# A change to a kernel

A Trainium2 kernel in raw Bass. Each change is traced through the code before it is run; then its result is given, and at the end why.

## The inputs

From the reference program:

~~~python
D_MODEL = 1024
BATCH = 1
SEQ = 256
DEPTH = 2
CHUNK = 64
N_MIXERS = 2
N_HEADS = 16
HEAD_DIM = D_MODEL // N_HEADS
IDX_HEADS = 8
IDX_DIM = 64
TOPK_MAX = 256
Q_BLOCK = 128
ATTN_SPLITS = (D_MODEL, 2 * D_MODEL, 3 * D_MODEL,
               3 * D_MODEL + IDX_HEADS * IDX_DIM,
               3 * D_MODEL + IDX_HEADS * IDX_DIM + IDX_DIM)
ATTN_PROJ = 3 * D_MODEL + IDX_HEADS * IDX_DIM + IDX_DIM + IDX_HEADS
SSM_WIDTH = D_MODEL
SSM_GROUP = 16
SSM_GROUPS = SSM_WIDTH // SSM_GROUP
SSM_STATE = 64
SSM_GROUP_BLOCK = 16
D_FF = 2816
CONV_WIDTH = 3
EPS = 1e-6
kernel_name = 'hybrid_dsa_s5_convffn_adaln'
_drawn_inputs = setup_inputs
def setup_inputs(seed: int = 0) -> dict:
    key = jax.random.key(seed)
    ks = jax.random.split(key, 24)
    f32 = jnp.float32
    n_attn = (DEPTH + 1) // 2
    n_ssm = DEPTH // 2
    G, P, GS = SSM_GROUPS, SSM_STATE, SSM_GROUP
    def nrm(k, shape, std):
        return std * jax.random.normal(k, shape, f32)
    lam_im_base = math.pi * jnp.arange(P, dtype=f32)
    return {
        'x': nrm(ks[0], (BATCH, SEQ, D_MODEL), 1.0),
        'c': nrm(ks[1], (BATCH, D_MODEL), 1.0),
        'mod_w': nrm(ks[2], (DEPTH, D_MODEL, 6 * D_MODEL), 0.5 * D_MODEL ** -0.5),
        'mod_b': nrm(ks[3], (DEPTH, 6 * D_MODEL), 0.02),
        'norm_mix_g': 1.0 + nrm(ks[4], (DEPTH, D_MODEL), 0.02),
        'norm_ffn_g': 1.0 + nrm(ks[5], (DEPTH, D_MODEL), 0.02),
        'attn_w_in': nrm(ks[6], (n_attn, D_MODEL, ATTN_PROJ), D_MODEL ** -0.5),
        'attn_w_out': nrm(ks[7], (n_attn, D_MODEL, D_MODEL), D_MODEL ** -0.5),
        'ssm_w_in': nrm(ks[8], (n_ssm, D_MODEL, SSM_WIDTH), D_MODEL ** -0.5),
        'ssm_lam_re': -0.5 + nrm(ks[9], (n_ssm, G, P), 0.01),
        'ssm_lam_im': lam_im_base + nrm(ks[10], (n_ssm, G, P), 0.01),
        'ssm_log_dt': jax.random.uniform(ks[11], (n_ssm, G), f32,
                                         minval=math.log(1e-3), maxval=math.log(1e-1)),
        'ssm_b_re': nrm(ks[12], (n_ssm, G, P, GS), (2.0 * GS) ** -0.5),
        'ssm_b_im': nrm(ks[13], (n_ssm, G, P, GS), (2.0 * GS) ** -0.5),
        'ssm_c_re': nrm(ks[14], (n_ssm, G, GS, P), 0.5),
        'ssm_c_im': nrm(ks[15], (n_ssm, G, GS, P), 0.5),
        'ssm_d': nrm(ks[16], (n_ssm, G, GS), 1.0),
        'ssm_w_glu': nrm(ks[17], (n_ssm, SSM_WIDTH, 2 * D_MODEL), SSM_WIDTH ** -0.5),
        'ffn_w_up': nrm(ks[18], (DEPTH, D_MODEL, 2 * D_FF), D_MODEL ** -0.5),
        'ffn_conv_w': nrm(ks[19], (DEPTH, CONV_WIDTH, 2 * D_FF), CONV_WIDTH ** -0.5),
        'ffn_conv_b': nrm(ks[20], (DEPTH, 2 * D_FF), 0.02),
        'ffn_w_down': nrm(ks[21], (DEPTH, D_FF, D_MODEL), D_FF ** -0.5),
        'final_g': 1.0 + nrm(ks[22], (D_MODEL,), 0.02),
    }
def setup_inputs(seed=0):
    import zlib
    import numpy as np
    out = dict(_drawn_inputs(seed))
    spreads = {}
    factors = {'norm_mix_g': 2.717,
     'norm_ffn_g': 6.643,
     'ssm_lam_re': 200.0,
     'ffn_conv_b': 7.192,
     'final_g': 24.568,
     'ssm_lam_im': 64.0,
     'ssm_log_dt': 64.0,
     'ssm_b_re': 64.0,
     'ssm_b_im': 64.0,
     'ssm_c_re': 64.0,
     'ssm_c_im': 64.0}
    for name, (base, spread) in spreads.items():
        noise = np.random.default_rng([zlib.crc32(name.encode()), seed]).standard_normal(out[name].shape)
        drawn = base * np.exp(spread * noise) if base else spread * noise
        out[name] = __import__('jax').numpy.asarray(drawn.astype(out[name].dtype))
    for name, factor in factors.items():
        out[name] = (out[name] * factor).astype(out[name].dtype)
    return out
~~~

## The kernel

This version passes the check below. Parts that the changes do not touch are left out, as marked.

~~~python
from contextlib import ExitStack
import numpy as np
import concourse.bass as bass
from concourse import mybir
from concourse.bass import ds
F32 = mybir.dt.float32
F32R = mybir.dt.float32r
ALU = mybir.AluOpType
ACT = mybir.ActivationFunctionType
AX = mybir.AxisListType
P = 128
D = 1024
KT = D // P
T = 256
HEADS, HD = 16, 64
PAIRS = HEADS // 2
IH = 8
KEEP = T // 4
FF = 2816
FT = FF // P
EPS = 1e-6
RAW, SPL = 6, 3
N_IN = 30
# ... lines 24 to 30 left out
W_SIN = W_FFN0 + N_FFN
# ... lines 32 to 34 left out
S_KI, S_WI, S_QI, S_Q, S_K, S_V = 0, 1, 2, 6, 14, 22
CH = 6 * D // 512
MS = 4
C_PROJ, C_ATT, C_FFN = 4, 6, 14
LCH = 4
NJ = T // LCH
PR = 32
TWO_PI = 6.283185307179586
# ... lines 43 to 48 left out
PRM = ["lr", "li", "ldt", "dt", "th", "mag", "sin", "cos", "are", "aim", "cre", "cim", "rho", "frac",
       "t0", "t1", "t2", "t3"]
PRM_IN = 3
def build(nc, t):
    with ExitStack() as ctx:
        def sb(name, shape, dt=F32):
            return ctx.enter_context(nc.sbuf_tensor(name, shape, dt))
        def sem(name):
            return ctx.enter_context(nc.semaphore(name))
        x = sb("x", [P, KT, T])
        hh = sb("hh", [P, KT, T], F32R)
        hl = sb("hl", [P, KT, T], F32R)
        raw = sb("raw", [P, RAW, 1024])
        whi = sb("whi", [P, SPL, 1024], F32R)
        wlo = sb("wlo", [P, SPL, 1024], F32R)
# ... lines 64 to 70 left out
        ident = sb("ident", [P, P])
        ones = sb("ones", [P, P])
        craw = sb("craw", [P, KT])
        cond = sb("cond", [P, KT, 3])
        picks = sb("picks", [P, 2])
        prm = sb("prm", [P, len(PRM), PR])
        conv = sb("conv", [P, 2, 4, 2 * FT])
        modc = sb("modc", [P, 2 * 48])
        modb = sb("modb", [P, 2 * 48])
        gains = sb("gains", [P, 5, KT])
        amul = sb("amul", [P, 4, KT])
# ... lines 82 to 84 left out
        jrow = sb("jrow", [P, NJ])
        slope = sb("slope", [P, HEADS])
        epsc = sb("epsc", [P, 1])
        idle = sb("idle", [P, 1])
        zrow = sb("zrow", [1, 512], mybir.dt.bfloat16)
        tmp = tmp8[:].rearrange("p (k t) -> p k t", k=KT)
# ... lines 91 to 95 left out
        qkv = carve(cur, N_IN * T).rearrange("p (n t) -> p n t", n=N_IN)
# ... lines 97 to 115 left out
        tab = carve(cur, 4096)
# ... lines 117 to 132 left out
        u = ffn[:].rearrange("p (m j l) -> p m j l", m=KT, l=LCH)
        cb = ffn[:, 0:1024].rearrange("p (a e t) -> p a e t", a=2, e=2)
        sg = ffn[:, 1024:1536].rearrange("p (a t) -> p a t", a=2)
        ab = ffn[:, 1536:2048].rearrange("p (a t) -> p a t", a=2)
        mslot = ([mraw[:, s, :] for s in range(MS)],
# ... lines 138 to 143 stand in the diff
            return prm[:, PRM.index(name), :]
        acc = ctx.enter_context(nc.psum_tensor("acc", [P, 4, 512], F32))
        up = ctx.enter_context(nc.psum_tensor("up", [P, 2, 512], F32))
        gv = ctx.enter_context(nc.psum_tensor("gv", [P, 512], F32))
        misc = ctx.enter_context(nc.psum_tensor("misc", [P, 512], F32))
        diag_ready, rstd_ready = sem("diag_ready"), sem("rstd_ready")
        fold_done = sem("fold_done")
        cond_in = sem("cond_in")
        prm_in = sem("prm_in")
        early_in = sem("early_in")
        small_in = sem("small_in")
        m_early = [sem(f"m_early{j}") for j in range(3 * MS)]
        sum_row, csum = sem("sum_row"), sem("csum")
        x_in = sem("x_in")
        w_loaded = [sem(f"w_loaded{j}") for j in range(RAW)]
# ... lines 159 to 164 stand in the diff
        mod_col = sem("mod_col")
        amul_ready = sem("amul_ready")
        set_up = sem("set_up")
        cond_ready = sem("cond_ready")
        prm_v, prm_a = sem("prm_v"), sem("prm_a")
        x_upd = sem("x_upd")
        sq_ready, ssum, rt_ready, ri_norm, hp_ready = (
            sem("sq_ready"), sem("ssum"), sem("rt_ready"), sem("ri_norm"), sem("hp_ready"))
        act_hi, act_lo = sem("act_hi"), sem("act_lo")
        qkv_ready = sem("qkv_ready")
# ... lines 175 to 188 left out
        st_done, st_ready = sem("st_done"), sem("st_ready")
        tab_arg, tab_ready = sem("tab_arg"), sem("tab_ready")
        u_ready = sem("u_ready")
        v_done, v_read, g_ready, g2_ready, rot_s, h_ready = (
            sem("v_done"), sem("v_read"), sem("g_ready"), sem("g2_ready"), sem("rot_s"), sem("h_ready"))
# ... lines 194 to 201 stand in the diff
            def load_w(n, i=0, free=True):
                if free:
                    sp_.wait_ge(lo_ready, n + RAW * i - RAW + 1)
                sp_.dma_start(raw[:, n % RAW, :], t["w"][n + RAW * i, :, :]).then_inc(w_loaded[n % RAW], 16)
            def load_m(c, i=0):
                for s in range(MS):
# ... lines 208 to 226 stand in the diff
            with sp_.Fori(0, 4) as i:
                for n in range(RAW, 2 * RAW):
                    load_w(n, i)
            for n in range(W_OUT, W_OUT + RAW):
                load_w(n)
            def load_att(c, i=0):
                for s in range(MS):
                    sp_.wait_ge(mod_used, (c - 2 + 2 * i) * MS + s + 1)
                    sp_.dma_start(mslot[c % 2][s], t["mw"][(c + 2 * i) * MS + s, :, :]).then_inc((m_loaded, m_odd)[c % 2][s], 16)
            with sp_.Fori(0, 3) as i:
# ... lines 237 to 249 left out
            first = W_SIN + 3
# ... lines 251 to 261 left out
        def _(pe):
            def three(out, n, cols, xh, xl, first, last, skip=False):
                w_h, w_l = whi[:, n % SPL, cols:cols + P], wlo[:, n % SPL, cols:cols + P]
# ... lines 265 to 267 left out
            def project(out, n, i=0, phase=None):
                pe.wait_ge(lo_ready, n + RAW * i + 1)
                for k in range(KT):
                    if phase is not None:
                        pe.wait_ge(act_lo, KT * phase + k + 1)
                    mm = three(out, n, k * P, hh[:, k, :], hl[:, k, :], k == 0, k == KT - 1)
                mm.then_inc(slot_used, 1)
            def gemv(c, i=0, slots=range(MS)):
# ... lines 276 to 278 left out
                for s in slots:
# ... lines 280 to 292 left out
                    for kk in range(2):
                        k = 2 * s + kk
                        j = k % 4
                        mm = pe.matmul(gv[32 * j:32 * j + 2, :], cond[:, k, 1 - odd:3 - odd],
# ... lines 297 to 299 left out
            def columns(pair, i=0):
                pe.wait_ge(gm_ready, pair + i + 1)
                if pair:
                    pe.wait_ge(mod_col, pair + i)
                for q in range(4):
                    mm = pe.matmul(misc[:, 2 * q:2 * q + 2], gm[:, q * P:(q + 1) * P], picks[:], start=True, stop=True)
                mm.then_inc(cols_done, 1)
            def open_bank(bank):
                pe.matmul(bank, zrow[:, 0:P], zrow[:], start=True, stop=True, skip_group_check=True)
            def part(out, n, tiles, phase):
                pe.wait_ge(lo_ready, n + 1)
                for k in tiles:
                    pe.wait_ge(act_lo, KT * phase + k + 1)
                    mm = three(out, n, k * P, hh[:, k, :], hl[:, k, :], k == 0, k == KT - 1, skip=True)
                    if k == KT - 1:
                        mm.then_inc(slot_used, 1)
            def project_two(outs, n, phase, opened=False, tiles=range(KT)):
                pe.wait_ge(lo_ready, n + 2)
                for k in tiles:
                    pe.wait_ge(act_lo, KT * phase + k + 1)
                    for j in range(2):
                        mm = three(outs[j], n + j, k * P, hh[:, k, :], hl[:, k, :], k == 0 and not opened,
                                   k == KT - 1, skip=True)
# ... lines 323 to 336 stand in the diff
                if meanwhile:
                    meanwhile()
                if n:
                    spread_root(n, spread)
            def spread_root(n, spread):
                for h in range(2):
# ... lines 343 to 366 stand in the diff
            pe.wait_ge(qkv_ready, RAW)
            for qt in range(2):
                mm = pe.transpose(misc[:, qt * P:(qt + 1) * P], qkv[:, S_WI, qt * P:(qt + 1) * P], ident[:])
            mm.then_inc(idx_done, 1)
            for step, (qt, keys) in enumerate(((1, T), (0, P))):
# ... lines 372 to 374 left out
                for h in range(IH):
                    r = HD * (h % 2)
                    mm = pe.matmul(acc[:, h % 4, (h // 4) * T:(h // 4) * T + keys],
                                   qkv[r:r + HD, S_QI + h // 2, qt * P:(qt + 1) * P], qkv[r:r + HD, S_KI, 0:keys],
                                   start=True, stop=True)
                mm.then_inc(idx_done, 1)
            pe.wait_ge(wit_ready, 1)
            columns(C_PROJ // 2)
            with pe.Fori(1, N_IN // RAW) as i:
                for n in range(RAW):
                    pe.wait_ge(qkv_ready, n - 1 + RAW * i)
# ... lines 386 to 388 left out
            def scores(p, a):
# ... lines 390 to 398 left out
                for kt in range(2):
                    mm = pe.transpose(acc[:, 2 * a + kt, 384:512], stage[:, a, 2, kt * P:(kt + 1) * P], ident[:])
                mm.then_inc(s_done, 1)
            def turn(p, a):
                pe.wait_ge(p_ready, 4 * (p + 1))
                pe.wait_ge(act_lo, KT + p)
                for e in range(2):
                    for b, src in ((0, T), (1, 0), (2, P)):
                        mm = pe.transpose(up[:, e, b * P:(b + 1) * P], sp[:, a, e, src:src + P], ident[:])
                mm.then_inc(tr_done, 1)
            def values(p, a):
                pe.wait_ge(tr_out, p + 1)
                pe.wait_ge(v_ready, p + 1)
                for e in range(2):
# ... lines 413 to 416 left out
                    mm = pe.matmul(up[rows, 1, 384:512], v1, pt[:, a, e, 2 * P:3 * P], start=False, stop=True)
# ... lines 418 to 461 left out
            def ffn_phase(layer, base, phase):
# ... lines 463 to 465 left out
                def down_step(par, n, i, s, last=False):
                    pe.wait_ge(lo_ready, n + RAW * i + 1)
                    pe.wait_ge(a_lo, FT * layer + s + 1)
                    for m in range(KT):
                        mm = three(acc[:, m // 2, (m % 2) * T:(m % 2 + 1) * T], n, m * P, ah[:, par, :], al[:, par, :],
# ... lines 471 to 498 left out
            def lag_kernels(mts):
                for mt in mts:
                    for q in range(4):
                        pair = mt * 4 + q
                        for r in range(2):
                            mm = pe.matmul(up[32 * q:32 * q + 32, mt // 4, (mt % 4) * P:(mt % 4 + 1) * P],
# ... lines 505 to 511 left out
            def transpose_b(mt):
# ... lines 513 to 515 left out
                for r, bank in ((0, gv), (1, misc)):
                    for q in range(4):
                        mm = pe.transpose(bank[:, q * P:(q + 1) * P], bpow_r[:, r, (4 * mt + q) * P:(4 * mt + q + 1) * P],
                                          ident[:])
                mm.then_inc(bt_done, 1)
            def stack_u(mt):
                pe.wait_ge(u_ready, mt + 1)
                for q in range(4):
                    for l in range(LCH):
                        mm = pe.matmul(acc[32 * l:32 * l + 32, mt % 2, T + q * NJ:T + (q + 1) * NJ],
                                       ident[:, 32 * q:32 * q + 32], u[:, mt, :, l], start=True, stop=True)
                mm.then_inc(st_done, 1)
            def inject(mt):
# ... lines 529 to 533 left out
                for r in range(2):
                    for q in range(4):
                        c = (4 * mt + q) * P
                        mm = pe.matmul(acc[:, 2 + mt % 2, (2 * q + r) * NJ:(2 * q + r + 1) * NJ],
# ... lines 538 to 548 left out
            def emit(mt):
# ... lines 550 to 553 left out
                for l in range(LCH):
                    for r in range(2):
                        for q in range(4):
                            pair = mt * 4 + q
                            mm = pe.matmul(y[32 * q:32 * q + 32, :, l], cpow[:, (l + 1) % 4, r, pair * 32:pair * 32 + 32],
                                           hst[:, r, q, :], start=False, stop=(l == LCH - 1 and r == 1),
                                           skip_group_check=True)
# ... lines 561 to 582 left out
            for m in range(KT):
                for g in range(2):
                    if m >= 2:
                        pe.wait_ge(glu_s, m - 1)
                    if m == 0 and g == 0:
                        part(acc[:, 2, 0:T], W_GLU + 2, range(2), 4)
                        project_two((acc[:, 0, 0:T], acc[:, 1, 0:T]), W_GLU, 4, tiles=range(KT - 1, KT))
                    elif m == 1 and g == 0:
                        part(acc[:, 2, 0:T], W_GLU + 2, range(2, KT), 4)
                    elif m > 0:
                        project(acc[:, 2 * (m % 2) + g, 0:T], W_GLU + 2 * m + g)
            pe.wait_ge(set_up, 5)
            norm(3, CH, misc[:, T:2 * T])
            ffn_phase(1, W_FFN1, 5)
            norm(4, CH, misc[:, T:2 * T])
# ... lines 598 to 604 stand in the diff
            def row_out(pair, i=0):
                act.wait_ge(mod_used, 2 * MS * (pair + i + 1))
                if pair:
                    act.wait_ge(cols_done, pair + i)
                act.activation(gm[:], gv[:], ACT.Copy).then_inc(gm_ready, 1)
            def load_m(c, i=0):
                for s in range(MS):
                    act.dma_start(mslot[c % 2][s], t["mw"][(c + i) * MS + s, :, :]).then_inc((m_loaded, m_odd)[c % 2][s], 16)
            def square(norm, k):
                if norm == 0:
                    if k % 2 == 0:
                        act.wait_ge(x_in, 64)
                else:
                    act.wait_ge(x_upd, KT * (norm - 1) + k + 1)
# ... lines 619 to 625 stand in the diff
            def fetch_root():
                act.activation(idle[:], epsc[:], ACT.Sqrt)
            def norm_hi(norm, phase, sh):
# ... lines 629 to 657 stand in the diff
                    act.wait_ge(mod_used, MS * (C_PROJ + 1))
                    load_m(C_PROJ + 2)
            for step, keys in enumerate((T, P)):
                act.wait_ge(idx_done, step + 2)
                if step:
                    row_out(C_PROJ // 2)
                    load_m(C_PROJ + 3)
# ... lines 665 to 677 stand in the diff
                    act.activation(sp[:, a, e, 0:T], sp[:, a, e, 0:T], ACT.Exp, bias=nmx[:, a, e:e + 1],
                                   accum_out=rs[:, a, e:e + 1]).then_inc(exp_done, 1)
                    act.activation(sp[:, a, e, T:T + P], sp[:, a, e, T:T + P], ACT.Exp,
                                   bias=nmx[:, a, 2 + e:3 + e], accum_out=rs[:, a, 2 + e:3 + e]).then_inc(exp_done, 1)
            def turned_out(p, a):
                act.wait_ge(tr_done, p + 1)
                act.activation(pt[:, a, :, :], up[:, :, 0:384], ACT.Copy).then_inc(tr_out, 1)
                act.wait_ge(pv_done, p + 1)
                act.activation(hh_f[:, ds(p * T, T)].rearrange("p (b t) -> p b t", b=2), up[:, :, 384:512],
                               ACT.Copy).then_inc(act_hi, 1)
            act.activation(idle[:], epsc[:], ACT.Exp)
# ... lines 689 to 712 left out
            def ffn_phase(layer, base):
                def chain_a(par, s, need):
                    act.wait_ge(slot_used, need)
                    for e in range(2):
                        act.activation(cb[:, par, e, :], up[:, par, e * T:(e + 1) * T], ACT.Identity,
                                       scale=conv[:, layer, 2, ds(s + e * FT, 1)],
                                       bias=conv[:, layer, 3, ds(s + e * FT, 1)]).then_inc(tap, 1)
# ... lines 720 to 825 left out
        def _(dve):
            def split_lo(n, i=0):
                dve.wait_ge(hi_ready, n + RAW * i + 1)
                dve.tensor_tensor(wlo[:, n % SPL, :], raw[:, n % RAW, :], whi[:, n % SPL, :].bitcast(F32),
                                  ALU.subtract).then_inc(lo_ready, 1)
            def col_out(pair, i=0):
                dve.wait_ge(cols_done, pair + i + 1)
                dve.tensor_tensor(modc[:, ds(8 * (pair + i), 8)].rearrange("p (e q) -> p q e", e=2),
                                  misc[:, 0:8].rearrange("p (q e) -> p q e", e=2),
                                  modb[:, ds(8 * (pair + i), 8)].rearrange("p (e q) -> p q e", e=2),
                                  ALU.add).then_inc(mod_col, 1)
            def scale_columns(norm, sc):
                dve.wait_ge(mod_col, (sc + 8) // 8)
                dve.scalar_tensor_tensor(amul[:, norm, :], modc[:, sc:sc + KT], 1.0, gains[:, norm, :],
                                         ALU.add, ALU.mult).then_inc(amul_ready, 1)
            def normalise(norm):
                dve.wait_ge(rt_ready, norm + 1)
                dve.reciprocal(rt[:], rt[:]).then_inc(ri_norm, 1)
                dve.wait_ge(ri_norm, norm + 1)
                for h in range(2):
                    dve.tensor_scalar(diag[:, h, :], ident[:], rt[:, h:h + 1], None, ALU.mult).then_inc(diag_ready, 1)
            def scaled(norm, k, spread=misc[:, T:2 * T]):
                dve.scalar_tensor_tensor(tmp[:, k, :], x[:, k, :], amul[:, norm, k:k + 1], spread,
                                         ALU.mult, ALU.mult).then_inc(hp_ready, 1)
            def low_in(k, phase, sh):
                dve.wait_ge(act_hi, KT * phase + k + 1)
# ... lines 852 to 858 stand in the diff
                for k in range(KT):
                    low_in(k, phase, sh)
                    if k + 2 < KT:
                        scaled(norm, k + 2)
                    if k == 3 and third is not None:
                        split_lo(third)
            dve.memset(gv[:], 0.0).then_inc(set_up, 1)
            dve.memset(zrow[:], 0.0).then_inc(set_up, 1)
            dve.memset(cond[:, :, 0], 0.0).then_inc(set_up, 1)
            dve.memset(cond[:, :, 2], 0.0).then_inc(set_up, 1)
# ... lines 869 to 899 left out
            step(dve.tensor_tensor(pr("t0"), pr("t0"), pr("t1"), ALU.add))
            step(dve.reciprocal(pr("t3"), pr("t0")))
            step(dve.tensor_scalar(pr("t2"), pr("are"), -1.0, None, ALU.add))
            step(dve.tensor_tensor(pr("t0"), pr("t2"), pr("lr"), ALU.mult))
            step(dve.tensor_tensor(pr("t1"), pr("aim"), pr("li"), ALU.mult))
            step(dve.tensor_tensor(pr("t0"), pr("t0"), pr("t1"), ALU.add))
            step(dve.tensor_tensor(pr("cre"), pr("t0"), pr("t3"), ALU.mult))
            step(dve.tensor_tensor(pr("t0"), pr("aim"), pr("lr"), ALU.mult))
            step(dve.tensor_tensor(pr("t1"), pr("t2"), pr("li"), ALU.mult))
# ... lines 909 to 931 stand in the diff
            dve.wait_ge(wit_ready, 1)
            for step, (qt, keys, off) in enumerate(((1, T, 0), (0, P, T))):
                dve.wait_ge(idx_relu, step + 1)
                for h in range(IH):
# ... lines 936 to 939 left out
                    else:
                        dve.wait_ge(idx_acc, step * 8 + h)
                        dve.scalar_tensor_tensor(out, r, wit[:, qt, h:h + 1], out, ALU.mult, ALU.add).then_inc(idx_acc, 1)
# ... lines 943 to 947 left out
            def top_k(i, slots):
                for n in slots:
                    if n < 4:
                        dve.wait_ge(sel, 2 + 8 * (i - 1) + 2 * n)
                    split_lo(n + SPL, i)
# ... lines 953 to 958 left out
            with dve.Fori(1, N_IN // RAW - 1) as i:
                top_k(i, range(RAW))
            top_k(N_IN // RAW - 1, range(RAW - 1))
            dve.wait_ge(sel, 34)
# ... lines 963 to 968 stand in the diff
                                             ALU.mult, ALU.add).then_inc(bias_ready, 1)
                dve.wait_ge(s_done, p + 1)
                if not (isinstance(p, int) and p < 2):
                    dve.wait_ge(tr_done, p - 1)
                for e in range(2):
                    dve.wait_ge(bias_ready, 2 * p + e + 1)
                    dve.scalar_tensor_tensor(sp[:, a, e, :], acc[:, 2 * a + e, 0:384], HD ** -0.5, bm[:, a, e, :],
                                             ALU.mult, ALU.add).then_inc(sp_ready, 1)
# ... lines 977 to 979 left out
            def v_out(p, a):
                if not (isinstance(p, int) and p < 2):
                    dve.wait_ge(pv_done, p - 1)
                dve.tensor_copy(vsb[:, a, :, :], acc[:, 2 * a:2 * a + 2, 384:512]).then_inc(v_ready, 1)
# ... lines 984 to 1038 left out
            def ffn_phase(layer, base):
# ... lines 1040 to 1093 left out
                for k in range(KT):
                    if k < KT - 2:
                        dve.wait_ge(fold_done, 3 * layer + k // 2 + 1)
                    else:
                        dve.wait_ge(slot_used, base + N_FFN)
                    residual(acc[:, k // 2, (k % 2) * T:(k % 2 + 1) * T], k, 48 * layer + 40)
            ffn_phase(0, W_FFN0)
            scale_columns(2, 48)
            scale_columns(3, 48 + 32)
            split_lo(W_SIN + 1)
            split_lo(W_SIN + 2)
            normalise(2)
            norm_out(2, 3, 56)
            def lags_out():
                dve.wait_ge(k_done, 1)
                dve.wait_ge(kz, 1)
                for q in (0, 2):
# ... lines 1111 to 1117 stand in the diff
                    dve.wait_ge(g2_ready, 8 * mt)
                pairs = slice(4 * mt, 4 * mt + 4)
                v = acc[:, 2 + mt % 2, :].rearrange("p (q r j) -> p q r j", q=4, r=2)
                shape = [P, 4, 2, NJ]
                dve.tensor_tensor(va, v, tcos_v[:, pairs, :].unsqueeze(2).broadcast_to(shape), ALU.mult).then_inc(v_read, 1)
                dve.tensor_tensor(vb, v, tsin_v[:, pairs, :].unsqueeze(2).broadcast_to(shape), ALU.mult).then_inc(v_read, 1)
                dve.wait_ge(v_read, 2 * mt + 2)
                dve.tensor_tensor(va[:, :, 0, :], va[:, :, 0, :], vb[:, :, 1, :], ALU.add).then_inc(g_ready, 1)
                dve.tensor_tensor(va[:, :, 1, :], va[:, :, 1, :], vb[:, :, 0, :], ALU.subtract).then_inc(g_ready, 1)
# ... lines 1127 to 1129 left out
                for q in range(4):
                    for r in range(2):
                        p_ = 4 * mt + q
                        dve.tensor_tensor_scan(g2[:, r, q, :],
                                               prm[:, PRM.index("rho"), p_:p_ + 1].broadcast_to([P, NJ]),
                                               va[:, q, r, :], 0.0, ALU.mult, ALU.add).then_inc(g2_ready, 1)
# ... lines 1136 to 1169 left out
            for m in range(KT):
# ... lines 1171 to 1175 left out
                dve.scalar_tensor_tensor(x[:, m, :], ab[:, m % 2, :], modc[:, 64 + m:65 + m], x[:, m, :],
                                         ALU.mult, ALU.add).then_inc(x_upd, 1)
# ... lines 1178 to 1184 left out
            for k in range(KT):
                dve.scalar_tensor_tensor(tmp[:, k, :], x[:, k, :], gains[:, 4, k:k + 1], misc[:, T:2 * T],
                                         ALU.mult, ALU.mult).then_inc(fin_ready, 1)
        @block.gpsimd
        def _(pool):
            tabs = [0]
            def tab_step(ins):
                ins.then_inc(tab_arg, 1)
                tabs[0] += 1
                if tabs[0] < TAB_STEPS:
                    pool.wait_ge(tab_arg, tabs[0])
            turns = arena[:, 13 * 1024:15 * 1024]
# ... lines 1197 to 1202 stand in the diff
            tab_step(pool.tensor_tensor(tsin, turns, tsin, ALU.subtract))
            tab_step(pool.tensor_scalar(turns, turns, 0.25, None, ALU.add))
            tab_step(pool.tensor_scalar(tcos, turns, ROUND, -ROUND, ALU.add, ALU.add))
            tab_step(pool.tensor_tensor(tcos, turns, tcos, ALU.subtract))
            for j, s in enumerate((S_Q, S_K, S_V)):
                for a in range(2):
                    pool.wait_ge(qkv_ready, s + a + 1)
                    pool.tensor_copy(stage[:, a, j, :], qkv[:, s + a, :]).then_inc(stage_ready, 1)
            pool.wait_ge(qkv_ready, N_IN)
            with pool.Fori(1, PAIRS // 2) as i:
                for a in range(2):
                    pool.wait_ge(s_done, 2 * i + a - 1)
                    for j, s in enumerate((S_Q, S_K, S_V)):
                        pool.tensor_copy(stage[:, a, j, :], qkv_f[:, ds((s + a + 2 * i) * T, T)]).then_inc(stage_ready, 1)
# ... lines 1217 to 1246 left out
            pool.wait_ge(act_lo, 16)
# ... lines 1248 to 1259 left out
                times(c_at(k + 1), c_at(k), "are", "aim", True)
            assert cnt[0] == PW_K
            pool.wait_ge(mod_used, 2 * CH * MS)
            pool.memset(mraw[:].rearrange("p a b -> p (a b)"), 0.0).then_inc(kz, 1)
            pool.wait_ge(k_done, 1)
# ... lines 1265 to 1271 stand in the diff
                sh4 = [P, 2, 4, NJ]
                pool.tensor_tensor(rot1, g2, tcos_v[:, pairs, :].unsqueeze(1).broadcast_to(sh4), ALU.mult).then_inc(rot_s, 1)
                pool.tensor_tensor(rot2, g2, tsin_v[:, pairs, :].unsqueeze(1).broadcast_to(sh4), ALU.mult).then_inc(rot_s, 1)
                pool.wait_ge(rot_s, 2 * mt + 2)
                if mt:
                    pool.wait_ge(y_done, mt)
                pool.tensor_tensor(hst[:, 0, :, 1:NJ], rot1[:, 0, :, 0:NJ - 1], rot2[:, 1, :, 0:NJ - 1],
                                   ALU.subtract).then_inc(h_ready, 1)
                pool.tensor_tensor(hst[:, 1, :, 1:NJ], rot1[:, 1, :, 0:NJ - 1], rot2[:, 0, :, 0:NJ - 1],
                                   ALU.add).then_inc(h_ready, 1)
# ... lines 1282 to 1284 left out
TAB_STEPS = 6
# ... lines 1286 to 1291 left out
def _ffn_weights(up, down):
    u, d = _weights(up), down.reshape(FT, P, D)
    order = [u[0], u[FT], u[1], u[FT + 1]]
# ... lines 1295 to 1302 left out
def _blocks(a):
# ... lines 1304 to 1307 left out
    return out.reshape(P, 1024)
def layout(i):
    f = np.float32
    w_in = i["attn_w_in"][0]
    qi0 = 3 * D
    ki0 = qi0 + IH * HD
    ki, wi = w_in[:, ki0:ki0 + HD], w_in[:, ki0 + HD:]
    w_first = np.concatenate([ki, ki, wi, np.zeros((D, P - IH), f), w_in[:, qi0:ki0], w_in[:, 0:qi0]], axis=1)
    glu = _weights(i["ssm_w_glu"][0])
    glu = glu.reshape(2, KT, P, D)[::-1].transpose(1, 0, 2, 3).reshape(N_GLU, P, D)
    stream = [*_weights(w_first), *_weights(i["attn_w_out"][0]),
# ... lines 1319 to 1326 stand in the diff
    conv = np.concatenate([i["ffn_conv_w"], i["ffn_conv_b"][:, None]], axis=1)
    slopes = (2.0 ** (-8.0 * np.arange(1, HEADS + 1, dtype=f) / HEADS)).astype(f)
    return {
        "w": np.stack(stream),
        "mw": mw,
        "x": i["x"][0].T.reshape(KT, P, T).transpose(1, 0, 2),
        "cond": _columns(i["c"][0]),
        "modb": _columns(mod_b).reshape(P, 96),
        "ident": np.eye(P, dtype=f),
        "ones": np.ones((P, P), f),
        "picks": np.stack([np.arange(P) % 32 == 0, np.arange(P) % 32 == 1], axis=1).astype(f),
# ... lines 1338 to 1367 left out
~~~

## The check

Each version is built for the chip and then run in the instruction-level simulator with its race detector on. The run must end, and the outputs must be finite and agree with the reference within bounds. A version can fail by a data race, a semaphore race, a deadlock, NaN or inf, wrong values, a read of memory that it has not written, or a refusal by the build. The simulator fills memory that was never written with NaN and refuses most reads of bytes that still belong to an earlier tile. The race detector takes semaphore waits and drains, with what follows from them, as order. Queue order serves between TensorE's matmuls and transposes, except in the row-tile case below; on another engine it does not order a compute instruction's write after an earlier compute instruction's read, whatever the distance. It also counts as data races, when nothing orders them, two engines on one PSUM bank and 32-partition quadrant, reads included; two matmuls from different row tiles of one tiling mode into one bank and quadrant; and two Pool instructions in which different Q7 cores both read or both write the same 16 partitions, the cores being counted from each operand's start partition. A wait on an engine's compute instruction covers its earlier compute instructions. Most reads of SBUF or PSUM bytes last written under another tensor's name are refused, padding included.

## Change 1, to the kernel above

~~~diff
--- before.py
+++ after.py
@@ -138,6 +138,9 @@
                  [tmp8[:, 0:1024], tmp8[:, 1024:2048], ffn[:, 0:1024], ffn[:, 1024:2048]])
         early = arena[:, 0:3 * MS * 1024].rearrange("p (s n) -> p s n", n=1024)
         qkv_f = arena[:, 0:N_IN * T]
+        raw_half = raw[:].rearrange("p s (h c) -> p s h c", h=2)
+        whi_half = whi[:].rearrange("p s (h c) -> p (s h) c", h=2)
+        wlo_half = wlo[:].rearrange("p s (h c) -> p (s h) c", h=2)
         hh_f = hh[:].rearrange("p k t -> p (k t)")
         hl_f = hl[:].rearrange("p k t -> p (k t)")
         def pr(name):
@@ -159,6 +162,8 @@
         m_loaded = [sem(f"m_loaded{j}") for j in range(MS)]
         m_odd = [sem(f"m_odd{j}") for j in range(MS)]
         hi_ready, lo_ready, slot_used = sem("hi_ready"), sem("lo_ready"), sem("slot_used")
+        first_hi, first_lo, first_used = sem("first_hi"), sem("first_lo"), sem("first_used")
+        ones_in = sem("ones_in")
         mod_used = sem("mod_used")
         gm_ready = sem("gm_ready")
         cols_done = sem("cols_done")
@@ -194,8 +199,9 @@
         y_done, yv_ready, yg_ready = sem("y_done"), sem("yv_ready"), sem("yg_ready")
         sig_ready, glu_s = sem("sig_ready"), sem("glu_s")
         fin_ready, out_done = sem("fin_ready"), sem("out_done")
-        N_PRM, N_EARLY, N_SMALL = 2, 6, 4
+        N_PRM, N_ONES, N_EARLY, N_SMALL = 2, 3, 3, 4
         N_SSM = 4
+        idx_bank = [acc[:, 0, 0:T], acc[:, 1, 0:T], acc[:, 2, 0:T], acc[:, 3, 0:T], up[:, 0, 0:T], up[:, 1, 0:T]]
         block = ctx.enter_context(nc.Block())
         @block.sync
         def _(sp_):
@@ -208,19 +214,25 @@
                     if not (isinstance(c, int) and isinstance(i, int) and c + i == 0):
                         sp_.wait_ge(mod_used, (c + i - 1) * MS + s + 1)
                     sp_.dma_start(mraw[:, s, :], t["mw"][(c + i) * MS + s, :, :]).then_inc(m_loaded[s], 16)
-            sp_.dma_start(craw[:], t["cond"]).then_inc(cond_in, 16)
-            for dst, name in ((prm[:, 0:PRM_IN, :], "prm"), (jrow[:], "jrow")):
-                sp_.dma_start(dst, t[name]).then_inc(prm_in, 16)
-            load_m(0)
-            for dst, name in ((modb[:], "modb"), (ones[:], "ones"), (ident[:], "ident"), (gains[:], "gains"),
-                              (epsc[:], "epsc"), (picks[:], "picks")):
-                sp_.dma_start(dst, t[name]).then_inc(early_in, 16)
+            def load_half(n, h):
+                sp_.dma_start(raw_half[:, n, h, :], t["w"][n, :, 512 * h:512 * h + 512]).then_inc(w_loaded[n], 16)
+            def load_early(c):
+                for s in range((c - 1) * MS, c * MS):
+                    sp_.dma_start(early[:, s, :], t["mw"][MS + s, :, :]).then_inc(m_early[s], 16)
             for k in range(0, KT, 2):
                 sp_.dma_start(x[:, k:k + 2, :], t["x"][:, k:k + 2, :]).then_inc(x_in, 16)
-            for s in range(3 * MS):
-                sp_.dma_start(early[:, s, :], t["mw"][MS + s, :, :]).then_inc(m_early[s], 16)
+            load_m(0)
+            for dst, name in ((ones[:], "ones"), (ident[:], "ident"), (epsc[:], "epsc")):
+                sp_.dma_start(dst, t[name]).then_inc(ones_in, 16)
+            load_early(1)
+            for dst, name in ((modb[:], "modb"), (gains[:], "gains"), (picks[:], "picks")):
+                sp_.dma_start(dst, t[name]).then_inc(early_in, 16)
             for n in range(RAW):
-                load_w(n, free=False)
+                load_half(n, 0)
+            load_early(2)
+            load_early(3)
+            for n in range(RAW):
+                load_half(n, 1)
             for dst, name in ((conv[:], "conv"), (dcol[:], "dcol"), (slope[:], "slope"), (ndist, "ndist")):
                 sp_.dma_start(dst, t[name]).then_inc(small_in, 16)
             load_m(4)
@@ -323,14 +335,16 @@
                         if k == KT - 1:
                             mm.then_inc(slot_used, 1)
             def norm(n, pairs, spread, meanwhile=None):
-                pe.wait_ge(gm_ready, pairs)
+                if pairs:
+                    pe.wait_ge(gm_ready, pairs)
                 for k in range(KT):
                     pe.wait_ge(sq_ready, KT * n + k + 1)
                     mm = pe.matmul(gv[32 * (k % 4):32 * (k % 4) + 1, 0:T], ones[:, 0:1], tmp[:, k, :],
                                    start=(k < 4), stop=(k >= 4))
                 mm.then_inc(ssum, 1)
                 pe.wait_ge(sum_row, n + 1)
-                pe.wait_ge(mod_col, pairs)
+                if pairs:
+                    pe.wait_ge(mod_col, pairs)
                 for h in range(2):
                     mm = pe.matmul(misc[:, 8 + h:9 + h], gm[:, h * P:(h + 1) * P], picks[:, 0:1], start=True, stop=True)
                 mm.then_inc(csum, 1)
@@ -343,24 +357,34 @@
                     pe.wait_ge(diag_ready, 2 * n + h + 1)
                     mm = pe.matmul(spread[:, h * P:(h + 1) * P], ones[:], diag[:, h, :], start=True, stop=True)
                 mm.then_inc(rstd_ready, 1)
+            def half(n, h):
+                pe.wait_ge((first_lo, lo_ready)[h], n + 1)
+                for kk in range(4):
+                    k = 4 * h + kk
+                    pe.wait_ge(act_lo, k + 1)
+                    w_h, w_l = whi_half[:, n, kk * P:(kk + 1) * P], wlo_half[:, n, kk * P:(kk + 1) * P]
+                    pe.matmul(idx_bank[n], w_h, hh[:, k, :], start=(k == 0), stop=False, skip_group_check=True)
+                    pe.matmul(idx_bank[n], w_h, hl[:, k, :], start=False, stop=False, skip_group_check=True)
+                    mm = pe.matmul(idx_bank[n], w_l, hh[:, k, :], start=False, stop=(k == KT - 1), skip_group_check=True)
+                mm.then_inc((first_used, slot_used)[h], 1)
             pe.wait_ge(set_up, 4)
+            pe.wait_ge(ones_in, 16 * N_ONES)
+            pe.wait_ge(early_in, 16 * N_EARLY)
+            norm(0, 0, None)
             pe.wait_ge(cond_ready, 1)
             gemv(0)
+            spread_root(0, misc[:, T:2 * T])
             gemv(1)
-            pe.wait_ge(early_in, 16 * N_EARLY)
             columns(0)
-            norm(0, 1, None)
+            for n in range(RAW):
+                half(n, 0)
+            pe.wait_ge(gm_ready, 1)
             gemv(2)
-            spread_root(0, up[:, 0, 0:T])
             gemv(3)
+            pe.wait_ge(hp_ready, 4)
             columns(1)
             for n in range(RAW):
-                if n >= 2:
-                    pe.wait_ge(qkv_ready, n - 1)
-                if n == 0:
-                    project_two((up[:, 0, 0:T], up[:, 1, 0:T]), 0, 0)
-                elif n > 1:
-                    project(up[:, n % 2, 0:T], n)
+                half(n, 1)
                 if n == 3:
                     gemv(C_PROJ)
             pe.wait_ge(mod_col, C_PROJ // 2)
@@ -598,7 +622,7 @@
         @block.scalar
         def _(act):
             def split_hi(n, i=0, ring=True):
-                act.wait_ge(w_loaded[n % RAW], 16 * (n // RAW + 1 + i))
+                act.wait_ge(w_loaded[n % RAW], 16 * (n // RAW + 2 + i))
                 if ring:
                     act.wait_ge(slot_used, n + RAW * i - SPL + 1)
                 act.activation(whi[:, n % SPL, :], raw[:, n % RAW, :], ACT.Copy).then_inc(hi_ready, 1)
@@ -619,7 +643,8 @@
                 act.activation(tmp[:, k, :], x[:, k, :], ACT.Square).then_inc(sq_ready, 1)
             def root(norm):
                 act.wait_ge(ssum, norm + 1)
-                act.wait_ge(cols_done, 1 if norm == 0 else C_FFN // 2 if norm == 1 else CH)
+                if norm:
+                    act.wait_ge(cols_done, C_FFN // 2 if norm == 1 else CH)
                 act.activation(gm[:, 0:T], gv[:, 0:T], ACT.Copy).then_inc(sum_row, 1)
                 act.wait_ge(csum, norm + 1)
                 act.activation(rt[:], misc[:, 8:10], ACT.Sqrt, scale=1.0 / D, bias=epsc[:, 0:1]).then_inc(rt_ready, 1)
@@ -629,29 +654,54 @@
                 for k in range(KT):
                     act.wait_ge(hp_ready, KT * norm + k + 1)
                     act.activation(hh[:, k, :], tmp[:, k, :], ACT.Identity, bias=modc[:, sh + k:sh + k + 1]).then_inc(act_hi, 1)
+            act.dma_start(craw[:], t["cond"]).then_inc(cond_in, 16)
+            for dst, name in ((prm[:, 0:PRM_IN, :], "prm"), (jrow[:], "jrow")):
+                act.dma_start(dst, t[name]).then_inc(prm_in, 16)
             act.wait_ge(cond_in, 16)
             act.activation(cond[:, :, 1], craw[:], ACT.Silu).then_inc(cond_ready, 1)
             act.wait_ge(prm_in, 16 * N_PRM)
             act.activation(pr("dt"), pr("ldt"), ACT.Exp).then_inc(prm_a, 1)
             act.wait_ge(prm_v, 1)
             act.activation(pr("mag"), pr("t0"), ACT.Exp).then_inc(prm_a, 1)
+            for k in range(KT):
+                square(0, k)
             act.wait_ge(prm_v, PRM_SIN)
             act.activation(pr("sin"), pr("t2"), ACT.Sin).then_inc(prm_a, 1)
             act.activation(pr("cos"), pr("t3"), ACT.Sin).then_inc(prm_a, 1)
+            act.wait_ge(ones_in, 16 * N_ONES)
+            root(0)
+            def first_half(n, h):
+                act.wait_ge(w_loaded[n], 16 * (h + 1))
+                if h:
+                    act.wait_ge(first_used, n + 1)
+                act.activation(whi_half[:, n, :], raw_half[:, n, h, :], ACT.Copy).then_inc((first_hi, hi_ready)[h], 1)
+            def first_in(k):
+                act.wait_ge(hp_ready, k + 1)
+                sh = 4 + k if k < 4 else 8 + k
+                act.activation(hh[:, k, :], tmp[:, k, :], ACT.Identity, bias=modc[:, sh:sh + 1]).then_inc(act_hi, 1)
+            act.wait_ge(csum, 1)
             row_out(0)
-            for k in range(KT):
-                square(0, k)
-            act.wait_ge(early_in, 16 * N_EARLY)
-            root(0)
+            first_half(0, 0)
+            first_half(1, 0)
+            act.wait_ge(mod_col, 1)
+            for k in range(4):
+                first_in(k)
+            for n in range(2, RAW):
+                first_half(n, 0)
             row_out(1)
-            for n in range(SPL):
-                split_hi(n, ring=False)
+            first_half(0, 1)
+            first_half(1, 1)
             act.wait_ge(mod_col, 2)
-            norm_hi(0, 0, 8)
+            for k in range(4, KT):
+                first_in(k)
+            for n in range(2, RAW):
+                first_half(n, 1)
             for n in range(RAW):
                 act.wait_ge(slot_used, n + 1)
-                act.activation(qkv[:, n, :], up[:, n % 2, 0:T], ACT.Copy).then_inc(qkv_ready, 1)
-                split_hi(n + SPL)
+                act.activation(qkv[:, n, :], idx_bank[n], ACT.Copy).then_inc(qkv_ready, 1)
+                if n % 2:
+                    act.wait_ge(w_loaded[n // 2], 16 * 3)
+                    act.activation(whi[:, n // 2, :], raw[:, n // 2, :], ACT.Copy).then_inc(hi_ready, 1)
                 if n == 3:
                     act.wait_ge(act_lo, KT)
                     load_m(C_PROJ + 1)
@@ -665,13 +715,20 @@
                     act.wait_ge(idx_acc, 8)
                 act.activation(rbuf[:, :, :, 0:keys], acc[:].rearrange("p b (h t) -> p b h t", h=2)[:, :, :, 0:keys],
                                ACT.Relu, scale=HD ** -0.5).then_inc(idx_relu, 1)
-            act.wait_ge(tab_arg, TAB_STEPS)
-            act.activation(tab, tab, ACT.Sin, scale=TWO_PI * (1 - 2 ** -23)).then_inc(tab_ready, 1)
-            with act.Fori(1, N_IN // RAW) as i:
+            def tile_out(n, i=0):
+                act.wait_ge(slot_used, n + RAW * i + 1)
+                act.activation(qkv_f[:, ds((n + RAW * i) * T, T)], up[:, n % 2, 0:T], ACT.Copy).then_inc(qkv_ready, 1)
+                split_hi(n + SPL, i)
+            with act.Fori(1, N_IN // RAW - 1) as i:
                 for n in range(RAW):
-                    act.wait_ge(slot_used, n + RAW * i + 1)
-                    act.activation(qkv_f[:, ds((n + RAW * i) * T, T)], up[:, n % 2, 0:T], ACT.Copy).then_inc(qkv_ready, 1)
-                    split_hi(n + SPL, i)
+                    tile_out(n, i)
+            for n in range(N_IN - RAW, N_IN):
+                tile_out(n)
+                part = n - N_IN + RAW - 1
+                if 0 <= part < 4:
+                    act.wait_ge(tab_arg, TAB_STEPS)
+                    piece = tab[:, part * 1024:(part + 1) * 1024]
+                    act.activation(piece, piece, ACT.Sin, scale=TWO_PI * (1 - 2 ** -23)).then_inc(tab_ready, 1)
             def exps(p, a):
                 act.wait_ge(mx_ready, 2 * (p + 1))
                 for e in range(2):
@@ -852,7 +909,7 @@
                 dve.scalar_tensor_tensor(hl[:, k, :], tmp[:, k, :], modc[:, sh + k:sh + k + 1],
                                          hh[:, k, :].bitcast(F32), ALU.add, ALU.subtract).then_inc(act_lo, 1)
             def norm_out(norm, phase, sh, third=None):
-                dve.wait_ge(amul_ready, norm + 1)
+                dve.wait_ge(amul_ready, norm + 2)
                 dve.wait_ge(rstd_ready, norm + 1)
                 scaled(norm, 0)
                 scaled(norm, 1)
@@ -909,23 +966,39 @@
             step(dve.tensor_tensor(pr("t0"), pr("t0"), pr("t1"), ALU.subtract))
             step(dve.tensor_tensor(pr("cim"), pr("t0"), pr("t3"), ALU.mult))
             assert np_[0] == PRM_STEPS
+            def first_half(n, h):
+                dve.wait_ge((first_hi, hi_ready)[h], n + 1)
+                dve.tensor_tensor(wlo_half[:, n, :], raw_half[:, n, h, :], whi_half[:, n, :].bitcast(F32),
+                                  ALU.subtract).then_inc((first_lo, lo_ready)[h], 1)
+            def first_scale(h):
+                dve.wait_ge(mod_col, h + 1)
+                dve.scalar_tensor_tensor(amul[:, 0, 4 * h:4 * h + 4], modc[:, 8 * h:8 * h + 4], 1.0,
+                                         gains[:, 0, 4 * h:4 * h + 4], ALU.add, ALU.mult).then_inc(amul_ready, 1)
+                dve.wait_ge(amul_ready, h + 1)
+                for k in range(4 * h, 4 * h + 4):
+                    scaled(0, k)
+            def first_low(k):
+                sh = 4 + k if k < 4 else 8 + k
+                dve.wait_ge(act_hi, k + 1)
+                dve.scalar_tensor_tensor(hl[:, k, :], tmp[:, k, :], modc[:, sh:sh + 1],
+                                         hh[:, k, :].bitcast(F32), ALU.add, ALU.subtract).then_inc(act_lo, 1)
             dve.wait_ge(early_in, 16 * N_EARLY)
-            col_out(0)
-            scale_columns(0, 0)
+            dve.wait_ge(ones_in, 16 * N_ONES)
             normalise(0)
-            dve.wait_ge(amul_ready, 1)
             dve.wait_ge(rstd_ready, 1)
-            for k in range(KT):
-                scaled(0, k, up[:, 0, 0:T])
-            col_out(1)
-            split_lo(0)
-            split_lo(1)
-            for k in range(KT):
-                low_in(k, 0, 8)
-                if k == 3:
-                    split_lo(2)
-            for n in range(RAW):
-                split_lo(n + SPL)
+            for h in range(2):
+                col_out(h)
+                first_scale(h)
+                first_half(0, h)
+                first_low(4 * h)
+                first_low(4 * h + 1)
+                first_half(1, h)
+                first_low(4 * h + 2)
+                first_low(4 * h + 3)
+                for n in range(2, RAW):
+                    first_half(n, h)
+            for n in range(RAW, RAW + SPL):
+                split_lo(n)
             dve.wait_ge(idx_done, 1)
             dve.tensor_scalar(wit, misc[:, 0:T].rearrange("p (q n) -> p q n", q=2)[:, :, 0:IH], float(IH) ** -0.5, None,
                               ALU.mult).then_inc(wit_ready, 1)
@@ -963,6 +1036,7 @@
             dve.tensor_scalar(msk, scr, TAKEN, MASKED, ALU.not_equal, ALU.mult).then_inc(sel, 1)
             dve.wait_ge(sel, 35)
             dve.wait_ge(small_in, 16 * N_SMALL)
+            dve.wait_ge(tab_arg, TAB_STEPS)
             def masked(p, a):
                 for e in range(2):
                     dve.scalar_tensor_tensor(bm[:, a, e, :], ndist, slope[:, ds(2 * p + e, 1)], msk,
@@ -1111,7 +1185,7 @@
                     rows = slice(32 * q, 32 * q + 32)
                     dve.tensor_copy(kbd[rows, :, :, 32 * q:32 * q + 32],
                                     up[rows, :, :].rearrange("p b (m l n) -> p (b m) l n", m=4, l=LCH)).then_inc(k_out, 1)
-            dve.wait_ge(tab_ready, 1)
+            dve.wait_ge(tab_ready, 4)
             def turn_in(mt):
                 dve.wait_ge(v_done, mt + 1)
                 if mt:
@@ -1197,6 +1271,7 @@
             ang = turns.rearrange("p (n j) -> p n j", j=NJ)
             shape = [P, PR, NJ]
             pool.wait_ge(prm_v, PRM_SIN)
+            pool.wait_ge(qkv_ready, RAW)
             tab_step(pool.tensor_tensor(ang, pr("frac").unsqueeze(2).broadcast_to(shape),
                                         jrow[:].unsqueeze(1).broadcast_to(shape), ALU.mult))
             tab_step(pool.tensor_scalar(tsin, turns, ROUND, -ROUND, ALU.add, ALU.add))
@@ -1265,7 +1340,7 @@
             times(c_at(0), c_at(3), "are", "aim", True)
             assert cnt[0] == PW_ALL
             step(pool.memset(hst[:, :, :, 0:1], 0.0))
-            pool.wait_ge(tab_ready, 1)
+            pool.wait_ge(tab_ready, 4)
             for mt in range(KT):
                 pool.wait_ge(g2_ready, 8 * (mt + 1))
                 pairs = slice(4 * mt, 4 * mt + 4)
@@ -1319,8 +1394,11 @@
               *_ffn_weights(i["ffn_w_up"][0], i["ffn_w_down"][0]), *_weights(i["ssm_w_in"][0]), *glu,
               *_ffn_weights(i["ffn_w_up"][1], i["ffn_w_down"][1])]
     order = [1, 0, 2, 3, 4, 5]
-    mod_w = i["mod_w"].reshape(2, D, 6, D)[:, :, order].reshape(2, D, 6 * D)
-    mod_b = i["mod_b"].reshape(2, 6, D)[:, order].reshape(2, 6 * D)
+    mod_w = i["mod_w"].reshape(2, D, 6, D)[:, :, order].reshape(2, D, CH, 512)
+    mod_b = i["mod_b"].reshape(2, 6, D)[:, order].reshape(2, CH, 512)
+    first = [0, 2, 1, 3, *range(4, CH)]
+    mod_w = np.stack([mod_w[0][:, first], mod_w[1]]).reshape(2, D, 6 * D)
+    mod_b = np.stack([mod_b[0][first], mod_b[1]]).reshape(2, 6 * D)
     mw = mod_w.reshape(2, MS, 2, P, CH, 512).transpose(0, 4, 1, 3, 2, 5).reshape(2 * CH * MS, P, 1024)
     q = np.arange(P)[:, None]
     ndist = -np.abs(np.concatenate([q + P - np.arange(T)[None], q - np.arange(P)[None]], axis=1)).astype(f)
~~~

### Trace

**Step 1. The hunks in order.**
- Views: `raw_half`, `whi_half`, `wlo_half` over the existing weight buffers.
- New semaphores `first_hi`, `first_lo`, `first_used`, `ones_in`; counts `N_ONES`=3, `N_EARLY`=3.
- `idx_bank`: acc banks 0..3 and up banks 0..1, columns 0:T.
- SP: x first, early loads split, each of the first six weight tiles loaded as two halves on `w_loaded[n]`.
- PE: `norm` allows zero pairs; `half(n, h)` replaces the first projections; gemv, columns and norm(0) reordered.
- ACT: cond/prm DMAs move to the ACT queue; `split_hi` waits one 16 more; halves split, the modulated input in two groups; tab Sin in four pieces.
- DVE: `first_half`, `first_scale`, `first_low`; `norm_out` waits `norm + 2`; extra `tab_arg` wait; `tab_ready` 4.
- Pool: waits `qkv_ready` RAW before the table, `tab_ready` 4.
- layout: first four mod chunks of layer 0 reordered 0,2,1,3.

**Step 2. Mod layout.** Does every reader of `modc` columns 0..15 follow the new order? Scale comes first after `order`, so chunks are 0,1 = scale halves and 2,3 = shift halves. With `[0, 2, 1, 3]`, columns 0..3 are scale k0-3, 4..7 shift k0-3, 8..11 scale k4-7, 12..15 shift k4-7. `first_scale(h)` reads `8*h:8*h+4`, and `sh = 4 + k if k < 4 else 8 + k` gives 4..7 and 12..15. Shapes: CH=12 and 12*512=6144=6*D. Consistent.

**Step 3. norm(0) ahead of the gemvs.** `gm` in root(0) is written from `gv`, which was memset (`set_up` 4), in columns 0:T; the csum matmul reads those 256 columns. `picks` is covered by `early_in` 48, `ones` by `ones_in` 48. PE gemv(0) overwrites gv after `sum_row` 1, hence after the ACT read. `row_out(0)` overwrites gm after `csum` 1, and `row_out(1)` after `cols_done` 1. gemv(2) comes after `gm_ready` 1, gemv(C_PROJ) after columns(1), which waits `gm_ready` 2. `epsc` is covered by `ones_in`, `gains` and `modb` by `early_in` on DVE.

**Step 4. The misc bank.** `spread_root` writes misc[T:2T] after `diag_ready`, later than the ACT read of misc[8:10]. DVE reads the spread in `scaled` k=0..3 only after `mod_col` 1, so after columns(0). columns(1) writes misc again: `pe.wait_ge(hp_ready, 4)` puts it after those four reads, and `mod_col` 1 after `col_out(0)`. k=4..7 run after `mod_col` 2. The next PE writer of misc, the transpose, follows `qkv_ready` RAW, which needs act_lo 8 through half(n,1). No same-bank overlap.

**Step 5. Accumulation over two visits.** half(n,0) begins bank n with `start=(k == 0)`; half(n,1) continues without it. The Trainium skill's PSUM page says a first_mm clears its whole bank's bits, so another start in banks acc 0..3 or up 0..1 would break this. The PE work in between is gemv(2), gemv(3), columns(1) and, at n=3, gemv(4), in gv and misc. The score matmuls into acc wait `qkv_ready` 6, after evacuation. ACT reads bank n after `slot_used` n+1 while PE works in another bank.

**Step 6. Half slots.** whi_half n is slot n//2, half n%2. ACT rewrites it at h=1 after `first_used` n+1; PE reached that after `first_lo`, so the DVE read is done too. Tile 6 goes to whi slot 0 at n=1 after `slot_used` 2, which covers halves 0 and 1; tiles 7 and 8 follow at n=3 and 5. raw slot 0 is reloaded by SP after `lo_ready` 1, incremented by the h=1 subtraction, so both halves are consumed.

**Step 7. Counts of `w_loaded`.** Slot j has 32 after both halves and 48 after tile 6+j. `16 * (n // RAW + 2 + i)` with n=3, i=1 (tile 9) gives 48; tile 27 as n=27, i=0 gives 96; as n=3, i=4 it would also be 96. The totals agree.

**Step 8. Can the wait for the first half be met by the second half's increments?** SP runs
`sp_.dma_start(raw_half[:, n, h, :], t["w"][n, :, 512 * h:512 * h + 512]).then_inc(w_loaded[n], 16)`
for n=0..5 with h=0, then `load_early(2)`, `load_early(3)`, then n=0..5 with h=1. Neither function contains a wait, and no `wait_ge` stands between the loops. Both DMAs on `w_loaded[0]` can therefore be in flight together. ACT waits
`act.wait_ge(w_loaded[n], 16 * (h + 1))`, which is 16 for h=0.
The Trainium skill's DMA page states that a DMA's 16 increments come from engines that finish independently, that completion is not FIFO per issuing engine, and that with two DMAs in flight on one semaphore a wait can pass on the later one's increments. So 16 can mean part of half 0 and part of half 1. The eight early loads between them are no order. Does something consume half 0 before half 1 is issued? No: the first waiting load in SP comes later, in `load_m(4)`. The fault stands for all six slots.

**Step 9. Is such sharing present elsewhere?** `x_in` has four DMAs and waits for the total, 64; `prm_in` waits 32, `ones_in` and `early_in` 48, `small_in` 64: full totals. `m_early` is one semaphore per load. `load_m(4)` on `m_loaded[s]` waits `mod_used` 13 and up, after gemv(0) consumed the first. Tile 6+j on `w_loaded[j]` waits `lo_ready`. Only the halves leave a partial count open.

**Step 10. Deadlock.** ACT row_out(0) waits mod_used 8: PE reaches gemv(1) through diag_ready, which needs only rt_ready and DVE normalise. first_half 0 and 1 precede `mod_col` 1, and DVE reaches `first_half(0, 0)` after its four scales. half(n,0) for n=2..5 follows ACT's later splits. row_out(1) needs gemv(3), after those. h=1 mirrors this. Pool's `qkv_ready` 6 comes before ACT's `tab_arg` wait at n=25. Nothing circular.

**Step 11. Remaining counts.** amul_ready: two increments for norm 0, so norm 1 needs 3, `norm + 2`. Tab pieces: n=25..28 give parts 0..3, four increments, and the printed waits are 4. The arena offset of `tab` and the attention buffers are in lines left out; the added DVE wait on `tab_arg` orders `masked` after the turns.

**Step 12. Weighing.** Orders, banks, layouts and counts close. The one fault met is the shared `w_loaded[n]`: the 16-count wait is unordered with the second half's increment, on every schedule, and is first met at `first_half(0, 0)`. The forecast is a semaphore race. The remaining doubt is whether the detector accepts two increments from one DMA queue as ordered.

Verdict before the run: it fails with a semaphore race (chance of passing: 17 in 100).

### Result

The version failed with a semaphore race.

~~~text
SemaphoreRace: Activation (I-3931) waits for semaphore $122 w_loaded0 >= 16, which can be met by SP (I-70) (incremented it to 16) and also by SP (I-84) (incremented it to 32): on hardware the wait may pass after either.
~~~

## Trying a fix

Step 8 found this: Activation waits for w_loaded0 >= 16 at `first_half(0, 0)`, while SP's I-70 (half 0, to 16) and I-84 (half 1, to 32) may be in flight together. Each first half needs its own semaphore, for all six slots; the later `w_loaded` counts then drop by 16.

~~~diff
--- before.py
+++ after.py
@@ -160,4 +160,5 @@
         x_in = sem("x_in")
         w_loaded = [sem(f"w_loaded{j}") for j in range(RAW)]
+        half_in = [sem(f"half_in{j}") for j in range(RAW)]
         m_loaded = [sem(f"m_loaded{j}") for j in range(MS)]
         m_odd = [sem(f"m_odd{j}") for j in range(MS)]
@@ -216,5 +217,5 @@
                     sp_.dma_start(mraw[:, s, :], t["mw"][(c + i) * MS + s, :, :]).then_inc(m_loaded[s], 16)
             def load_half(n, h):
-                sp_.dma_start(raw_half[:, n, h, :], t["w"][n, :, 512 * h:512 * h + 512]).then_inc(w_loaded[n], 16)
+                sp_.dma_start(raw_half[:, n, h, :], t["w"][n, :, 512 * h:512 * h + 512]).then_inc((half_in, w_loaded)[h][n], 16)
             def load_early(c):
                 for s in range((c - 1) * MS, c * MS):
@@ -623,5 +624,5 @@
         def _(act):
             def split_hi(n, i=0, ring=True):
-                act.wait_ge(w_loaded[n % RAW], 16 * (n // RAW + 2 + i))
+                act.wait_ge(w_loaded[n % RAW], 16 * (n // RAW + 1 + i))
                 if ring:
                     act.wait_ge(slot_used, n + RAW * i - SPL + 1)
@@ -672,5 +673,5 @@
             root(0)
             def first_half(n, h):
-                act.wait_ge(w_loaded[n], 16 * (h + 1))
+                act.wait_ge((half_in, w_loaded)[h][n], 16)
                 if h:
                     act.wait_ge(first_used, n + 1)
@@ -701,5 +702,5 @@
                 act.activation(qkv[:, n, :], idx_bank[n], ACT.Copy).then_inc(qkv_ready, 1)
                 if n % 2:
-                    act.wait_ge(w_loaded[n // 2], 16 * 3)
+                    act.wait_ge(w_loaded[n // 2], 16 * 2)
                     act.activation(whi[:, n // 2, :], raw[:, n // 2, :], ACT.Copy).then_inc(hi_ready, 1)
                 if n == 3:
~~~

Each half now has one DMA on its semaphore, so 16 means that half alone. The second half brings `w_loaded[j]` to 16 and tile 6+j to 32, a load held back by `lo_ready` until both halves are consumed; tile 27 is the fifth count, 80. The new risks are six more semaphores, whose total is not printed, and a fault over buffers in left-out lines that the first message hid. The counts close, so passing is more likely than not. Chance of passing: 77 in 100.

The patched version passed the check.

The pass confirms that with `half_in[n]` for the first halves and the lowered `w_loaded` counts no race, deadlock or wrong value is left in the simulator; the patched version was not run on a chip. It cures the fault and adds no wait: the load order, the halves and their overlap all stay. It gives up six semaphores, which the build accepted. No other printed place needs mending. The hunks were tested only together.

## Why change 1 failed

The deciding rule is on the DMA page of the Trainium skill: a DMA's engines post their increments independently and completion is not FIFO per issuer, so two DMAs in flight on one semaphore can fill a partial count together. A run on a chip could go wrong: the Copy may read a first half that has only partly landed (not run there).

The kernel before the change loaded each whole tile with one DMA per slot and gated the reload with `lo_ready`.

The trace in hindsight. Step 8 decided it and holds, and step 12 named the place met first. Step 7's totals recount correctly: 48 for tile 9 and 96 for tile 27 under the failing version.

The result settles step 12's doubt: one DMA queue does not count as order between the two increments. The patched version's pass supports, in the simulator, the closures of steps 2 to 6, 10 and 11, whose lines it keeps. Step 11 left the arena offsets to lines not printed.

To carry over. When one DMA into a slot is split into two, check whether both pieces add to the same semaphore while a wait asks for only the first piece's count; unless the second piece is ordered after that wait, or after the first piece's increments, give each piece its own semaphore or wait for the count of both.
